# A change to a kernel

A Trainium2 kernel in raw Bass. Each change is traced through the code before it is run; then its result is given, and at the end why.

## The inputs

From the reference program:

~~~python
D_MODEL = 1024
BATCH = 1
SEQ = 512
DEPTH = 1
NSA_HEADS = 8
NSA_KV_HEADS = 2
NSA_GROUP = NSA_HEADS // NSA_KV_HEADS
HEAD_DIM = 64
CMP_BLOCK = 32
CMP_STRIDE = 16
CMP_HIDDEN = 256
SEL_BLOCK = 64
SEL_TOPK = 8
WINDOW = 256
WIN_QBLOCK = 128
FORCE_SCORE = 1.0e4
RET_HEADS = 4
RET_QK_DIM = 64
RET_V_DIM = 128
RET_CHUNK = 128
D_FF = 4 * D_MODEL
ROPE_THETA = 10000.0
EPS = 1e-6
NEG_INF = -1.0e30
NSA_Q_DIM = NSA_HEADS * HEAD_DIM
NSA_KV_DIM = NSA_KV_HEADS * HEAD_DIM
NSA_GATE_DIM = 3 * NSA_HEADS
RET_QK_WIDTH = RET_HEADS * RET_QK_DIM
RET_V_WIDTH = RET_HEADS * RET_V_DIM
MIX_WIDTH = NSA_Q_DIM + RET_V_WIDTH
IN_SIZES = [NSA_Q_DIM, NSA_KV_DIM, NSA_KV_DIM, NSA_KV_DIM, NSA_KV_DIM, NSA_KV_DIM, NSA_KV_DIM,
            NSA_GATE_DIM, RET_QK_WIDTH, RET_QK_WIDTH, RET_V_WIDTH, RET_V_WIDTH]
IN_WIDTH = sum(IN_SIZES)
MLSTM_HEADS = 4
MLSTM_WIDTH = D_MODEL
MLSTM_VDIM = MLSTM_WIDTH // MLSTM_HEADS
MLSTM_QKDIM = MLSTM_VDIM // 2
MLSTM_CONV = 4
MLSTM_CHUNK = 64
def setup_inputs(seed=0):
    out = dict(first_inputs(seed))
    for name, value in second_inputs(seed + 1).items():
        if name != "x":
            out[name + "_2"] = value
    return out
def setup_inputs(seed=0):
    import zlib
    import numpy as np
    out = dict(_drawn_inputs(seed))
    spreads = {}
    factors = {'q_norm_w': 8.0,
     'k_norm_w': 8.0,
     'cmp_pe_k': 30.894,
     'cmp_pe_v': 7.093,
     'ret_norm_w': 3.652}
    for name, (base, spread) in spreads.items():
        noise = np.random.default_rng([zlib.crc32(name.encode()), seed]).standard_normal(out[name].shape)
        drawn = base * np.exp(spread * noise) if base else spread * noise
        out[name] = __import__('jax').numpy.asarray(drawn.astype(out[name].dtype))
    for name, factor in factors.items():
        out[name] = (out[name] * factor).astype(out[name].dtype)
    return out
~~~

## The kernel

This version passes the check below. Parts that the changes do not touch are left out, as marked.

~~~python
import math
from contextlib import ExitStack
import numpy as np
import concourse.bass as bass
from concourse import mybir
F32 = mybir.dt.float32
F32R = mybir.dt.float32r
ALU = mybir.AluOpType
ACT = mybir.ActivationFunctionType
AX = mybir.AxisListType.X
P = 128
S = 512
NT = S // P
# ... lines 14 to 19 left out
RET_H, RET_DK, RET_DV = 4, 64, 128
# ... lines 21 to 24 left out
FF2_GROUPS = [8, 8, 6]
ALPHA = 2.0 ** 0.25
# ... lines 27 to 39 stand in the diff
    return [[0, 1, 2, 3], [4, 5]] if half == 0 else [[0, 1], [2, 3, 4, 5]]
def token_chunks(name, kn):
    return [(f"{name}.{half}.{q}", 4 * len(ks)) for half in range(2) for q, ks in enumerate(token_pieces(kn, half))]
def plan_chunks():
    ch = [(n, 8) for n in WIN] + [("pad0", 8)] + token_chunks("wout", 8)
# ... lines 45 to 60 left out
CHUNKS = plan_chunks()
INDEX = {name: g for g, (name, _) in enumerate(CHUNKS)}
# ... lines 63 to 65 left out
def last_tile(g):
    return (FIRST_BLOCK[g + 1] - 1) // TILE_BLOCKS
# ... lines 68 to 82 left out
def constants():
# ... lines 84 to 111 left out
    decay = np.where(d >= 0, gamma[None, :, None] ** np.maximum(d, 0), 0.0) * RET_DK ** -0.5
    masks = np.concatenate([causal, window, cmp_mask.reshape(P, -1)], 1)
    return {"con": con, "rope": rope.reshape(P, 1024), "masks": masks, "decay": decay.reshape(P, 2048)}
def build(nc, d, out):
    ctx = ExitStack()
    with ctx:
        sems = {}
        def sem(name):
            if name not in sems:
                sems[name] = ctx.enter_context(nc.semaphore(name))
            return sems[name]
# ... lines 123 to 128 left out
        def at(name, shape, off, dt=F32):
            return nc.alloc_sbuf_tensor_at(name, shape, dt, offset=off)
# ... lines 131 to 134 left out
        RING = 6
# ... lines 136 to 138 left out
        offA = region(32768)
        Ahi, Alo = at("Ahi", [P, 8, S], offA, F32R), at("Alo", [P, 8, S], offA + 16384, F32R)
        offB = region(32768)
        Bhi, Blo = at("Bhi", [P, 8, S], offB, F32R), at("Blo", [P, 8, S], offB + 16384, F32R)
        offX = region(16384)
        X = at("X", [P, NT, D], offX)
        offY = region(16384)
# ... lines 146 to 150 left out
        st4 = new("st4", [P, NT, 2, 6])
        nmr = new("nmr", [P, NT])
        mv = new("mv", [P, NT, 2])
        sd = new("sd", [P, NT])
# ... lines 155 to 160 left out
        offF = base[0]
        Fb = [new(f"F{i}", [P, S]) for i in range(2)]
        offR = base[0]
        def c_(name, rows=P):
            a, n = CON[name]
            return con[0:rows, a:a + n]
        def p_(name, i=0, n=1, rows=P):
            a = PAR[name][0] + i
            return par[0:rows, a:a + n]
        ident = c_("ident")
        eps = {"rms": con[:, CON["eps"][0]:CON["eps"][0] + 1], "ln": con[:, CON["eps"][0] + 1:CON["eps"][0] + 2]}
        cur = [offR]
# ... lines 173 to 180 left out
        RQ = rest("RQ", [P, 2, S])
        RK = rest("RK", [P, 2, S])
        RG = rest("RG", [P, 4, S])
        VT = rest("VT", [P, 2, NT, P])
        RV = rest("RV", [P, NT, 4, P])
# ... lines 186 to 193 left out
        vc2 = at("vc2", [P, 2, S], offY + 4096)
        kcp = [at("kcp", [P, 16, 2, NCMP], offY + 8192), at("vcp", [P, 16, 2, NCMP], offY + 8192 + 3968)]
        HK = [rest("HK", [P, 2, 2, NCMP]), rest("HV", [P, 2, 2, NCMP])]
        HVr = rest("HVr", [P, 2, 2, 4, NCMP_PAD])
        KCM = rest("KCM", [P, 2, NCMP_PAD])
# ... lines 199 to 224 stand in the diff
        cur[0] = offU
        offC = cur[0]
        adaw = [rest(f"adaw{i}", [P, D]) for i in range(3)]
        cB = rest("cB", [P, D])
        offX8 = cur[0]
# ... lines 230 to 256 left out
        cur[0] = offR
# ... lines 258 to 261 left out
        cur[0] = offU
# ... lines 263 to 273 left out
        cur[0] = offU
# ... lines 275 to 287 left out
        TRI = [0, 512, 896, 1152]
# ... lines 289 to 305 left out
        def full(name):
            pool, b, k = product[name]
            return sem(f"full_{pool}{b}"), k
        def taken(name):
            pool, b, k = product[name]
            return sem(f"free_{pool}{b}"), k
        def bank_of(name):
            pool, b, _ = product[name]
            return pools[pool][b]
# ... lines 315 to 317 left out
            def did(self, name):
                self.given[name] = self.given.get(name, 0) + 1
                return self.given[name]
            def due(self, name, k=1):
                self.waited[name] = self.waited.get(name, 0) + k
                return self.waited[name]
        @block.tensor
        def _(pe):
            T = Count()
            def bank(pool):
                n = used[pool]
                b, k = n % len(pools[pool]), n // len(pools[pool])
                if k:
                    pe.wait_ge(sem(f"free_{pool}{b}"), k)
                used[pool] += 1
                return pools[pool][b], (pool, b, k + 1)
            def done(ins, name, where):
                ins.then_inc(sem(f"full_{where[0]}{where[1]}"), 1)
                product[name] = where
            def blocks_of(ps, name, hi, lo, ks):
                g = INDEX[name]
                kn = CHUNKS[g][1]
                for k in ks:
                    b = FIRST_BLOCK[g] + k
                    t, c = b // TILE_BLOCKS, b % TILE_BLOCKS
                    if c % 4 == 0:
                        pe.wait_ge(sem("lo_split"), 4 * t + c // 4 + 1)
                    wh, wl = (w[t % 2][:, c * P:(c + 1) * P] for w in (whi, wlo))
                    pe.matmul(ps[:], wh, hi[:, k], start=(k == 0), stop=False)
                    pe.matmul(ps[:], wh, lo[:, k], start=False, stop=False)
                    ins = pe.matmul(ps[:], wl, hi[:, k], start=False, stop=(k == kn - 1))
                return ins
# ... lines 350 to 360 left out
            def turn(name, srcs, pool="T", width=P, rows=P, cols=P):
                ps, where = bank(pool)
                for i, s in enumerate(srcs):
                    ins = pe.transpose(ps[0:cols, i * width:i * width + rows], s, ident[0:rows, 0:rows])
                done(ins, name, where)
# ... lines 366 to 369 left out
            def token_gemm(name, hi, lo, kn, ready, turns=False, s=None):
# ... lines 371 to 400 left out
                def run(q, i):
                    ks = (first, second)[q]
# ... lines 403 to 433 left out
            def post1(n, c):
                if n in NORMED:
                    pe.wait_ge(*taken(n))
                    ps, where = bank("T")
                    done(pe.matmul(ps[:], c_("mean64"), SQ[:], start=True, stop=True), f"ssq_{n}", where)
                elif n in TURNED:
                    pe.wait_ge(*taken(n))
                    if n == "gate":
                        turn_gate(n, c)
                    else:
                        turn(f"turn_{n}", [F4[c % 4][:, i * P:(i + 1) * P] for i in range(NT)])
# ... lines 445 to 483 left out
            def compressed_scores(i):
                if i == 0:
                    pe.wait_ge(*taken("kcmp"))
                for g in range(GROUPS):
                    ps, where = bank("T")
                    for r in range(REP):
                        ins = pe.matmul(ps[:, r * NCMP_PAD:(r + 1) * NCMP_PAD],
                                        Q[64 * g:64 * g + 64, r, i * P:(i + 1) * P],
                                        KCM[64 * g:64 * g + 64, g, :], start=True, stop=True)
                    done(ins, f"cs{i}.{g}", where)
# ... lines 494 to 502 stand in the diff
                    post1(WIN[c - 1], c - 1)
                if c >= 2:
                    post2(WIN[c - 2], c - 2)
                if c in (11, 12):
                    hidden(c - 11)
                elif c == 14:
                    hidden_turn(0)
                    hidden_turn(1)
                elif c == 15:
# ... lines 512 to 526 stand in the diff
                i, hh, b = UNITS[u]
                g, r = divmod(hh, REP)
                k0, nk = keys(i, b)
                ps, where = bank("T")
                done(pe.matmul(ps[:, 0:nk * P], Q[64 * g:64 * g + 64, r, i * P:(i + 1) * P],
# ... lines 532 to 538 left out
            def pair_values(u):
# ... lines 540 to 551 left out
                for j in range(nk):
                    for g in range(GROUPS):
                        ins = pe.matmul(o[g], VT[:, b, k0 + j, g * DH:(g + 1) * DH], PT[(u + g) % RING][:, j, :],
                                        start=False, stop=(b == 1 and j == nk - 1))
                        if j == nk - 1:
                            if r == REP - 1 and b == 1 and g == 1:
                                done(ins, f"o{i}", obank[1])
                            else:
                                ins.then_inc(sem("pv_done"), 1)
            for u in range(0, len(UNITS) + 6, 2):
# ... lines 562 to 592 stand in the diff
                    if g == 0 and j == 0:
                        gemm_pair(["up0.0", "up0.1"])
                    elif g or j > 1:
                        gemm(f"up{g}.{j}", Ahi, Alo)
# ... lines 597 to 624 left out
            def run_outputs(half):
# ... lines 626 to 630 left out
                ks = range(8 * half, 8 * half + 8)
# ... lines 632 to 657 left out
            def mlstm_values(h):
# ... lines 659 to 661 left out
                for i in range(NT):
                    ps, where = bank("O" if i < 2 else "T")
                    for j in range(i + 1):
                        at_ = [0, 512, 896, 1152][j] + (i - j) * P
# ... lines 666 to 723 left out
                    pe.wait_ge(sem("B_ready"), T.due("B_ready", 8))
# ... lines 725 to 744 left out
        def _(act):
            A = Count()
            split = [0]
            def hi_upto(t):
                while split[0] <= min(t, NTILES - 1):
                    n = split[0]
                    act.wait_ge(sem(f"raw_in{n % RAW}"), 16 * (n // RAW + 1))
                    if n >= 2:
                        pool, b, k = product[CHUNKS[last_chunk_of_tile(n - 2)][0]]
                        act.wait_ge(sem(f"full_{pool}{b}"), k)
                    act.activation(whi[n % 2][:], raw[n % RAW][:], ACT.Copy).then_inc(sem("hi_split"), 1)
                    split[0] += 1
# ... lines 757 to 763 left out
                act.activation(sdx[:, i:i + 1], v_, ACT.Sqrt, bias=eps[e_]).then_inc(sem("sd_ready"), 1)
# ... lines 765 to 812 left out
            def a_post1(n, c):
                if n in NORMED:
                    act.wait_ge(*full(f"ssq_{n}"))
                    ps = bank_of(f"ssq_{n}")
                    if NORMED.index(n):
                        act.wait_ge(sem("rs_used"), A.due("rs_used"))
                    ins = act.activation(RS[:], ps[:], ACT.Sqrt, bias=eps["rms"])
                    ins.then_inc(taken(f"ssq_{n}")[0], 1)
                elif n in TURNED:
                    act.wait_ge(*full(f"turn_{n}"))
                    ps = bank_of(f"turn_{n}")
                    if n == "gate":
                        ins = act.activation(GT[:], ps[:, 0:96].rearrange("p (i c) -> p i c", i=NT), ACT.Copy)
                    elif n[0] == "v":
                        ins = act.activation(VT[:, "sw".index(n[1])], ps[:].rearrange("p (i c) -> p i c", i=NT),
                                             ACT.Copy)
                    else:
                        ins = act.activation(RV[:, :, int(n[2])], ps[:].rearrange("p (i c) -> p i c", i=NT),
                                             ACT.Copy)
                    ins.then_inc(taken(f"turn_{n}")[0], 1)
            def c_exp(i):
                act.wait_ge(sem("cs_ready"), A.due("cs_ready"))
                if i >= 2:
                    act.wait_ge(*full(f"ct{i - 2}"))
                act.activation(cP[i % 2][:], cS[i % 2][:], ACT.Exp, scale=DH ** -0.5).then_inc(sem("ce_ready"), 1)
                act.wait_ge(sem("ce_ready"), A.did("ce_ready"))
            def c_turned(i):
                act.wait_ge(*full(f"ct{i}"))
                act.activation(cT[:, i], bank_of(f"ct{i}")[:, 0:2 * P].rearrange("p (a b) -> p a b", a=2), ACT.Copy)\
                   .then_inc(taken(f"ct{i}")[0], 1)
            for c, n in enumerate(WIN):
                ps = take(n)
                f = F4[c % 4]
                if c >= 4:
                    old = WIN[c - 4]
                    if old in ROPED:
                        act.wait_ge(sem("roped"), ROPED.index(old) + 1)
                    elif old in TURNED:
                        act.wait_ge(*full(f"turn_{old}"))
                if n in NORMED:
                    if NORMED.index(n):
                        act.wait_ge(*full(f"ssq_{NORMED[NORMED.index(n) - 1]}"))
# ... lines 855 to 862 left out
                elif n[:2] == "rg":
                    act.activation(RG[:, int(n[2])], ps[:], ACT.Silu).then_inc(taken(n)[0], 1)
                else:
# ... lines 866 to 889 stand in the diff
                        rows = slice(32 * r, 32 * r + 32)
# ... lines 891 to 901 stand in the diff
                    for t, src in ((kc2, K[:, 0]), (vc2, VC[:])):
                        for g in range(2):
# ... lines 904 to 912 stand in the diff
                    act.wait_ge(*full(f"pt{u - RING}"))
                n = keys(UNITS[u][0], UNITS[u][2])[1] * P
                act.activation(Pr[u % RING][:, 0:n], sS[u % RING][:, 0:n], ACT.Exp, scale=-1.0,
                                      bias=NM[:, u:u + 1], accum_out=SUM[:, u:u + 1]).then_inc(sem("e_done"), 1)
                act.wait_ge(sem("e_done"), A.did("e_done"))
            def pts(u):
# ... lines 919 to 921 left out
                if u >= RING:
                    act.wait_ge(*values_done(u - RING))
                act.activation(PT[u % RING][:, 0:nk], ps[:, 0:nk * P].rearrange("p (a b) -> p a b", a=nk),
                                      ACT.Copy).then_inc(taken(f"pt{u}")[0], 1)
            for u in range(len(UNITS) + 4):
                if u < len(UNITS):
# ... lines 928 to 937 stand in the diff
            act.activation(cB[:], cB[:], ACT.Silu).then_inc(sem("cB_ready"), 1)
            act.wait_ge(sem("cB_ready"), A.did("cB_ready"))
            act.activation(s16[:, 0], p_("ldt", 0, 16), ACT.Exp).then_inc(sem("s5_a"), 1)
# ... lines 941 to 1052 left out
                act.wait_ge(sem("rvar_ready"), A.due("rvar_ready"))
                act.activation(sd[:], sd[:], ACT.Sqrt).then_inc(sem("sd_ready"), 1)
                act.wait_ge(sem("sd_ready"), A.did("sd_ready"))
# ... lines 1056 to 1144 left out
            for n in range(DC):
                for x, nm, fn, bias in [(1, "gv", ACT.Copy, None), (2, "gg", ACT.Sigmoid, None),
# ... lines 1147 to 1150 left out
                    kw = {"bias": p_(bias, n)} if bias else {}
# ... lines 1152 to 1163 left out
                   .then_inc(sem("sd_ready"), 1)
# ... lines 1165 to 1211 left out
        def _(dve):
            v = Count()
            tt, ts, stt = dve.tensor_tensor, dve.tensor_scalar, dve.scalar_tensor_tensor
            def half_stats(i, x):
                dve.bn_stats(st4[:, i, x, :], X[:, i, x * S:(x + 1) * S]).then_inc(sem("dve_step"), 1)
                dve.wait_ge(sem("dve_step"), v.did("dve_step"))
# ... lines 1218 to 1220 left out
                    ins.then_inc(sem("dve_step"), 1)
                    dve.wait_ge(sem("dve_step"), v.did("dve_step"))
# ... lines 1223 to 1226 left out
                dve.wait_ge(sem("sd_ready"), v.due("sd_ready"))
                ins = dve.reciprocal(sd[:, i:i + 1], sdx[:, i:i + 1])
                if not rms:
                    ins.then_inc(sem("dve_step"), 1)
                    dve.wait_ge(sem("dve_step"), v.did("dve_step"))
# ... lines 1232 to 1240 left out
                dve.tensor_copy(h, f).then_inc(sem("dve_step"), 1)
                dve.wait_ge(sem("dve_step"), v.did("dve_step"))
# ... lines 1243 to 1264 left out
                    ins.then_inc(sem("dve_step"), 1)
                    dve.wait_ge(sem("dve_step"), v.did("dve_step"))
# ... lines 1267 to 1278 left out
            def split_to(hi, lo, f, name):
                dve.tensor_copy(hi, f).then_inc(sem("dve_step"), 1)
                dve.wait_ge(sem("dve_step"), v.did("dve_step"))
                tt(lo, f, rd(hi), ALU.subtract).then_inc(sem(name), 1)
                dve.wait_ge(sem(name), v.did(name))
# ... lines 1284 to 1301 left out
                tt(o, f[:], rope[:, 0], ALU.mult).then_inc(sem("dve_step"), 1)
                dve.wait_ge(sem("dve_step"), v.did("dve_step"))
                tt(Fb[0][:], ps[:], rope[:, 1], ALU.mult).then_inc(taken(f"rot_{n}")[0], 1)
                dve.wait_ge(*taken(f"rot_{n}"))
                tt(o, o, Fb[0][:], ALU.add).then_inc(sem("roped"), 1)
                dve.wait_ge(sem("roped"), v.did("roped"))
            def blocks_of(w):
                src, pe_ = ((kc2, "pek"), (vc2, "pev"))[w]
                view = src[:].rearrange("p g (n l) -> p l g n", l=16)
                for half in range(2):
                    for l in range(8):
                        lp = half * 8 + l
                        ins = ts(kcp[w][:, lp], view[:, 2 * l, :, half:half + NCMP], p_(pe_, lp), None, ALU.add)
                ins.then_inc(sem("cmp_in"), 1)
                dve.wait_ge(sem("cmp_in"), v.did("cmp_in"))
                if w:
                    dve.memset(VB[:], 0.0).then_inc(sem("vb_zero"), 1)
                    dve.wait_ge(sem("vb_zero"), v.did("vb_zero"))
# ... lines 1320 to 1327 left out
            def cmp_scores(i):
                mb = cm[:, 0, i, :].unsqueeze(1).to_broadcast([P, HEADS, NCMP_PAD])
                c = cS[i % 2]
                for g in range(GROUPS):
                    dve.wait_ge(*full(f"cs{i}.{g}"))
                    ps = bank_of(f"cs{i}.{g}")
                    tt(c[:, 4 * g:4 * g + 4], ps[:, 0:P].rearrange("p (h n) -> p h n", h=REP),
                              mb[:, 4 * g:4 * g + 4], ALU.add).then_inc(taken(f"cs{i}.{g}")[0], 1)
                    dve.wait_ge(*taken(f"cs{i}.{g}"))
                dve.tensor_reduce(m8[0][:], c[:], AX, ALU.max).then_inc(sem("dve_step"), 1)
                dve.wait_ge(sem("dve_step"), v.did("dve_step"))
                tt(c[:], c[:], m8[0][:].unsqueeze(2).to_broadcast([P, HEADS, NCMP_PAD]), ALU.subtract).then_inc(sem("cs_ready"), 1)
                dve.wait_ge(sem("cs_ready"), v.did("cs_ready"))
            def cmp_probs(i):
                m1 = cm[:, 1, i, :].unsqueeze(1).to_broadcast([P, HEADS, NCMP_PAD])
                c = cP[i % 2]
                dve.wait_ge(sem("ce_ready"), v.due("ce_ready"))
                dve.tensor_reduce(m8[1][:], c[:], AX, ALU.add).then_inc(sem("dve_step"), 1)
                dve.wait_ge(sem("dve_step"), v.did("dve_step"))
                dve.reciprocal(m8[2][:], m8[1][:]).then_inc(sem("dve_step"), 1)
                dve.wait_ge(sem("dve_step"), v.did("dve_step"))
                tt(m8[3][:], m8[2][:], GT[:, i, 0:8], ALU.mult)
                tt(c[:], c[:], m1, ALU.mult).then_inc(sem("dve_step"), 1)
# ... lines 1351 to 1357 stand in the diff
                    dve.reciprocal(RS[:], RS[:]).then_inc(sem("dve_step"), 1)
                    dve.wait_ge(sem("dve_step"), v.did("dve_step"))
                    w = p_("qn") if m[0] == "q" else p_("kn", ["kc", "ks", "kw"].index(m))
                    f = F4[(c - 1) % 4]
                    stt(f[:], f[:], w, RS[:], ALU.mult, ALU.mult).then_inc(sem("rope_in"), 1)
                    dve.wait_ge(sem("rope_in"), v.did("rope_in"))
                    dve.sem_inc(sem("rs_used"), 1)
                elif 1 <= c <= len(WIN) and WIN[c - 1] in ROPED:
                    dve.wait_ge(*taken(WIN[c - 1]))
                    dve.sem_inc(sem("rope_in"), 1)
                    v.did("rope_in")
                if c >= 2 and WIN[c - 2] in ROPED:
                    rope_chunk(WIN[c - 2], c - 2)
                if c == 8:
                    dve.memset(KCM[:], 0.0).then_inc(sem("kcm_zero"), 1)
                    dve.memset(HVr[:], 0.0)
# ... lines 1374 to 1388 stand in the diff
                n = keys(i, b)[1] * P
                dve.wait_ge(*full(f"s{u}"))
                ps = bank_of(f"s{u}")
                if u >= RING:
                    dve.wait_ge(sem("e_done"), u - RING + 1)
                m = masks[:, 384 - i * P:384 - i * P + n] if b == 0 else masks[:, 896 + 384 - n:896 + 384]
                dve.tensor_tensor_reduce(sS[u % RING][:, 0:n], ps[:, 0:n], m, -DH ** -0.5, -NEG, ALU.add, ALU.min,
                                                NM[:, u:u + 1]).then_inc(taken(f"s{u}")[0], 1)
                dve.wait_ge(*taken(f"s{u}"))
            def gated(u):
# ... lines 1399 to 1401 left out
                if u % 2 == 0:
                    dve.wait_ge(sem("e_done"), u + 2)
                    dve.reciprocal(MX[:, u:u + 2], SUM[:, u:u + 2]).then_inc(sem("dve_step"), 1)
                    dve.wait_ge(sem("dve_step"), v.did("dve_step"))
# ... lines 1406 to 1409 left out
            def mixed(i):
# ... lines 1411 to 1414 left out
                dve.tensor_copy(Bhi[:, 0:4, cols], o4).then_inc(sem("dve_step"), 1)
                dve.wait_ge(sem("dve_step"), v.did("dve_step"))
                tt(Blo[:, 0:4, cols], o4, rd(Bhi[:, 0:4, cols]), ALU.subtract).then_inc(taken(f"o{i}")[0], 1)
                dve.wait_ge(*taken(f"o{i}"))
# ... lines 1419 to 1424 stand in the diff
                if u >= 10 and (u - 10) % 16 == 15:
                    mixed((u - 10) // 16)
# ... lines 1427 to 1480 stand in the diff
                    add_token(name, 0, i)
                    half_stats(i, 0)
# ... lines 1483 to 1507 left out
                tt(c16(1), lre, c16(0), ALU.mult).then_inc(sem("dve_step"), 1)
                dve.wait_ge(sem("dve_step"), v.did("dve_step"))
                tt(c16(2), lim, c16(0), ALU.mult).then_inc(sem("s5_d"), 1)
                dve.wait_ge(sem("s5_d"), v.did("s5_d"))
                ts(c16(8), c16(2), 1.0 / (2 * math.pi), ROUND, ALU.mult, ALU.add).then_inc(sem("dve_step"), 1)
                dve.wait_ge(sem("dve_step"), v.did("dve_step"))
                ts(c16(8), c16(8), ROUND, None, ALU.subtract).then_inc(sem("dve_step"), 1)
                dve.wait_ge(sem("dve_step"), v.did("dve_step"))
# ... lines 1516 to 1519 left out
                    stt(c16(2), c16(8), -k, c16(2), ALU.mult, ALU.add).then_inc(sem("dve_step"), 1)
                    dve.wait_ge(sem("dve_step"), v.did("dve_step"))
                ts(c16(5), c16(2), math.pi - 1e-6, -math.pi + 1e-6, ALU.min, ALU.max).then_inc(sem("dve_step"), 1)
                dve.wait_ge(sem("dve_step"), v.did("dve_step"))
                stt(c16(6), c16(5), -1.0, c16(5), ALU.mult, ALU.max).then_inc(sem("dve_step"), 1)
                dve.wait_ge(sem("dve_step"), v.did("dve_step"))
# ... lines 1526 to 1529 left out
                tt(ar1, mag, co, ALU.mult).then_inc(sem("dve_step"), 1)
                dve.wait_ge(sem("dve_step"), v.did("dve_step"))
                ts(ar1, ar1, 1.0, None, ALU.subtract).then_inc(sem("dve_step"), 1)
                dve.wait_ge(sem("dve_step"), v.did("dve_step"))
                tt(ai, mag, si, ALU.mult).then_inc(sem("dve_step"), 1)
                dve.wait_ge(sem("dve_step"), v.did("dve_step"))
                tt(den, lre, lre, ALU.mult).then_inc(sem("dve_step"), 1)
                dve.wait_ge(sem("dve_step"), v.did("dve_step"))
                tt(t1, lim, lim, ALU.mult).then_inc(sem("dve_step"), 1)
                dve.wait_ge(sem("dve_step"), v.did("dve_step"))
                tt(den, den, t1, ALU.add).then_inc(sem("dve_step"), 1)
                dve.wait_ge(sem("dve_step"), v.did("dve_step"))
                dve.reciprocal(den, den).then_inc(sem("dve_step"), 1)
                dve.wait_ge(sem("dve_step"), v.did("dve_step"))
                for z, (a, b_, op) in ((zr, (ar1, ai, ALU.add)), (zi, (ai, ar1, ALU.subtract))):
                    tt(t1, a, lre, ALU.mult).then_inc(sem("dve_step"), 1)
                    dve.wait_ge(sem("dve_step"), v.did("dve_step"))
                    tt(t2, b_, lim, ALU.mult).then_inc(sem("dve_step"), 1)
                    dve.wait_ge(sem("dve_step"), v.did("dve_step"))
                    tt(z, t1, t2, op).then_inc(sem("dve_step"), 1)
                    dve.wait_ge(sem("dve_step"), v.did("dve_step"))
                    tt(z, z, den, ALU.mult).then_inc(sem("dve_step"), 1)
                    dve.wait_ge(sem("dve_step"), v.did("dve_step"))
                dve.tensor_copy(pw[:, 0, 0], co).then_inc(sem("dve_step"), 1)
                dve.wait_ge(sem("dve_step"), v.did("dve_step"))
                dve.tensor_copy(pw[:, 0, 1], si).then_inc(sem("dve_step"), 1)
                dve.wait_ge(sem("dve_step"), v.did("dve_step"))
            def s5_squares(m0, m1):
                for m in range(m0, m1):
                    tt(t1, pw[:, m, 0], pw[:, m, 0], ALU.mult).then_inc(sem("dve_step"), 1)
                    dve.wait_ge(sem("dve_step"), v.did("dve_step"))
                    tt(t2, pw[:, m, 1], pw[:, m, 1], ALU.mult).then_inc(sem("dve_step"), 1)
# ... lines 1562 to 1642 left out
            def s5_out(h):
                shape = [P, S5_PAIRS // 2, STEPS, S5_C]
                ks = slice(8 * h, 8 * h + 8)
# ... lines 1646 to 1767 left out
            def run_states(half):
                ks = slice(8 * half, 8 * half + 8)
# ... lines 1770 to 2003 left out
        def _(sp):
            L = Count()
            def tiles(a, b):
                pairs = (b - a) // 2
                if a >= RAW and pairs > 2:
                    with sp.Fori(0, pairs) as pair:
                        for x in range(2):
                            slot = (a + x) % RAW
                            sp.wait_ge(sem("lo_split"), pair * 8 + 4 * (a + x - RAW + 1))
# ... lines 2013 to 2015 left out
                for t in range(a, b):
                    if t >= RAW:
                        sp.wait_ge(sem("lo_split"), 4 * (t - RAW + 1))
                    sp.dma_start(raw[t % RAW][:], d["ws"][t]).then_inc(sem(f"raw_in{t % RAW}"), 16)
# ... lines 2020 to 2022 left out
            for i in range(NT):
                sp.dma_start(X[:, i, :], xv[i]).then_inc(sem(f"x_in{i}"), 16)
                if i == 0:
                    sp.dma_start(con[:], d["con"]).then_inc(sem("con_in"), 16)
                    sp.dma_start(par[:], d["par"]).then_inc(sem("par_in"), 16)
                    tiles(0, 1)
            tiles(1, 2)
            for w, nm in enumerate(("w1k", "w1v")):
# ... lines 2031 to 2051 stand in the diff
                    sp.wait_ge(*full(f"xT1.{i}.{x}"))
            for x in range(2):
                sp.dma_start(bri[x][:], d[["bre", "bim"][x]].rearrange("p (a b) -> p a b", a=16))\
                  .then_inc(sem("s5_in"), 16)
            for t in range(48):
                if t % 2 == 0:
                    tiles(n_out + t // 2, n_out + t // 2 + 1)
                if t >= 3:
                    sp.wait_ge(sem("ada_used"), t - 2)
# ... lines 2061 to 2064 left out
            for i in range(NT):
                for x in range(2):
                    sp.wait_ge(*full(f"xT2.{i}.{x}"))
# ... lines 2068 to 2072 left out
            sp.wait_ge(sem("A_ready"), 24)
            sp.dma_start(Fb[1][:], d["skip"]).then_inc(sem("s5_in"), 16)
# ... lines 2075 to 2103 left out
def stream_weights(w):
    sizes = [512] + [128] * 6 + [24, 256, 256, 512, 512]
    off = np.concatenate([[0], np.cumsum(sizes)])
# ... lines 2107 to 2115 left out
    def of(name):
# ... lines 2117 to 2129 left out
        if name[:2] in ("wo", "dn", "mi", "fd"):
            base, half, q = name.split(".")
            half, ks = int(half), token_pieces(6 if base == "fd2" else 8, int(half))[int(q)]
# ... lines 2133 to 2225 left out
~~~

## The check

Each version is built for the chip and then run in the instruction-level simulator with its race detector on. The run must end, and the outputs must be finite and agree with the reference within bounds. A version can fail by a data race, a semaphore race, a deadlock, NaN or inf, wrong values, a read of memory that it has not written, or a refusal by the build. The simulator fills memory that was never written with NaN and refuses most reads of bytes that still belong to an earlier tile.

## Change 1, to the kernel above

~~~diff
--- before.py
+++ after.py
@@ -27,13 +27,14 @@
 RMS_EPS, LN_EPS = 1e-6, 1e-5
 NEG = -1.0e30
 ROUND = 12582912.0
-WIN = (["kc", "vc", "q0", "q1", "q2", "q3", "ks", "kw", "vs", "vw", "gate", "rq0", "rq1", "rk0", "rk1"]
-       + [f"rg{i}" for i in range(4)] + [f"rv{i}" for i in range(4)])
+WIN = (["kc", "vc", "q0", "q1", "q2", "q3", "ks", "kw", "vs", "vw", "gate",
+       "rq0", "rk0", "rv0", "rq1", "rk1", "rv1", "rg0", "rv2", "rg1", "rv3", "rg2", "rg3"])
 NORMED = [n for n in WIN if n in ("kc", "ks", "kw") or (n[0] == "q" and n != "gate")]
 ROPED = [n for n in WIN if n in NORMED or n[:2] in ("rq", "rk")]
 TURNED = [n for n in WIN if n in ("vs", "vw", "gate") or n[:2] == "rv"]
 SPILLED = [f"{nm}{n}" for nm in ("xm", "om", "ga", "gb") for n in range(DC)]
 HEAD_AT = [12, 17, 22, 27]
+RET_AT = [15, 17, 19, 21]
 def token_pieces(kn, half):
     if kn == 8:
         return [[0, 1, 2, 3], [4, 5, 6, 7]]
@@ -199,26 +200,21 @@
         w2k = rest("w2k", [P, 2, P])
         w2v = rest("w2v", [P, 2, DH])
         m8 = [rest(f"m8{i}", [P, 8]) for i in range(4)]
+        offS = cur[0]
         cS = [rest(f"cS{i}", [P, HEADS, NCMP_PAD]) for i in range(2)]
+        SUM, MX, NM = (at(n, [P, 64], offS + 256 * i) for i, n in enumerate(("SUM", "MX", "NM")))
         cP = [rest(f"cP{i}", [P, HEADS, NCMP_PAD]) for i in range(2)]
         HS = [at(f"HS{i}", [P, CMP_HID], offB + 1024 * i) for i in range(2)]
         cT = at("cT", [P, NT, 2, P], offB + 8192)
         masks = at("masks", [P, 1536], offB + 24576)
         VB = at("VB", [P, 2, REP, DH], offY)
-        o = offX
-        SUM = at("SUM", [P, 64], o + 13824)
-        MX = at("MX", [P, 64], o + 14080)
-        NM = at("NM", [P, 64], o + 14336)
-        o = offA
-        decay = at("decay", [P, 4, S], o + 6144)
-        sS = [at(f"sS{i}", [P, S], [o + 14336 + 2048 * i, offX, offY + 2048, offY + 4096][max(0, i - 2)])
-              for i in range(RING)]
-        Pr = [at(f"Pr{i}", [P, S], [o + 20480 + 2048 * i, offX + 2048, offY + 6144, offY + 8192][max(0, i - 2)])
-              for i in range(RING)]
-        PT = [at(f"PT{i}", [P, NT, P], [o + 26624 + 2048 * i, offF + 2048, offY + 10240, offY + 12288][max(0, i - 2)])
-              for i in range(RING)]
-        RW = [at(f"RW{i}", [P, 1280], o + 14336 + 5120 * i) for i in range(2)]
-        YN = at("YN", [P, NT, P], o + 14336 + 10240)
+        decay = at("decay", [P, 4, S], offB + 16384)
+        RW = [at(f"RW{i}", [P, 1280], offY + 2048 + 5120 * i) for i in range(2)]
+        YN = at("YN", [P, NT, P], offY + 12288)
+        turns_at = [offA + 2048 * i for i in range(16)] + [offF + 2048, offY + 14336]
+        sS = [at(f"sS{i}", [P, S], turns_at[i]) for i in range(RING)]
+        Pr = [at(f"Pr{i}", [P, S], turns_at[RING + i]) for i in range(RING)]
+        PT = [at(f"PT{i}", [P, NT, P], turns_at[2 * RING + i]) for i in range(RING)]
         cur[0] = offR
         ctab, stab, dec = (rest(n, [P, S5_PAIRS, RUN]) for n in ("ctab", "stab", "dec"))
         offU = cur[0] + 4096
@@ -494,9 +490,43 @@
             def compressed_turn(i):
                 pe.wait_ge(sem("cp_ready"), T.due("cp_ready"))
                 turn(f"ct{i}", [cP[i % 2][:, 4 * g:4 * g + 4, :].rearrange("p a b -> p (a b)") for g in range(2)])
+            def retention_scores(h):
+                k, off = divmod(h, 2)
+                rows = slice(64 * off, 64 * off + 64)
+                pe.wait_ge(sem("roped"), ROPED.index(f"rk{k}") + 1)
+                for j in range(NT):
+                    ps, where = bank("T")
+                    done(pe.matmul(ps[:, 0:S - j * P], RK[rows, k, j * P:(j + 1) * P], RQ[rows, k, j * P:S],
+                                   start=True, stop=True), f"rs{h}.{j}", where)
+            def retention_values(h):
+                pe.wait_ge(*taken(f"turn_rv{h}"))
+                pe.wait_ge(sem("rw_ready"), T.due("rw_ready", NT))
+                ps, where = bank("O")
+                for i in range(NT):
+                    for j in range(i + 1):
+                        at_ = TRI[j] + (i - j) * P
+                        ins = pe.matmul(ps[:, i * P:(i + 1) * P], RW[h % 2][:, at_:at_ + P], RV[:, j, h, :],
+                                        start=(j == 0), stop=(j == i))
+                done(ins, f"ry{h}", where)
+            def retention_turn(h):
+                pe.wait_ge(sem("yn_ready"), T.due("yn_ready"))
+                turn(f"mixT{4 + h}", [YN[:, i, :] for i in range(NT)])
+            def retention_step(c):
+                for h, b in enumerate(RET_AT):
+                    if c == b:
+                        retention_scores(h)
+                    elif c == b + 1:
+                        retention_values(h)
+                    elif c == b + 3 and h < RET_H - 1:
+                        retention_turn(h)
             for c, n in enumerate(WIN):
                 if c == 0:
                     gemm_pair(WIN[0:2])
+                elif c >= RET_AT[0]:
+                    ps, where = bank("G")
+                    blocks_of(ps, n, Ahi, Alo, range(4))
+                    retention_step(c)
+                    done(blocks_of(ps, n, Ahi, Alo, range(4, 8)), n, where)
                 elif c >= 2:
                     gemm(n, Ahi, Alo)
                 if c >= 1:
@@ -512,15 +542,10 @@
                     compressed_keys()
                 elif c == 16:
                     compressed_values()
-                elif c in (17, 18):
-                    compressed_scores(2 * c - 34)
-                    compressed_scores(2 * c - 33)
-                elif c in (19, 20):
+                if 17 <= c < 21:
+                    compressed_scores(c - 17)
+                if 19 <= c < 23:
                     compressed_turn(c - 19)
-                elif c == 22:
-                    compressed_turn(2)
-            post1(WIN[-1], len(WIN) - 1)
-            compressed_turn(3)
             product["pad0"] = product[WIN[-1]]
             pe.wait_ge(*taken("vcmp"))
             def scores(u):
@@ -562,31 +587,13 @@
                 if u < len(UNITS):
                     scores(u)
                     scores(u + 1)
+                if u == 2:
+                    retention_turn(RET_H - 1)
                 if 4 <= u < len(UNITS) + 4:
                     probs(u - 4)
                     probs(u - 3)
                 if u >= 6:
                     pair_values(u - 6)
-            for h in range(RET_H + 2):
-                if h < RET_H:
-                    c, off = divmod(h, 2)
-                    rows = slice(64 * off, 64 * off + 64)
-                    for j in range(NT):
-                        ps, where = bank("T")
-                        done(pe.matmul(ps[:, 0:S - j * P], RK[rows, c, j * P:(j + 1) * P], RQ[rows, c, j * P:S],
-                                       start=True, stop=True), f"rs{h}.{j}", where)
-                if h >= 2:
-                    pe.wait_ge(sem("yn_ready"), T.due("yn_ready"))
-                    turn(f"mixT{2 + h}", [YN[:, i, :] for i in range(NT)], "G")
-                if 1 <= h <= RET_H:
-                    pe.wait_ge(sem("rw_ready"), T.due("rw_ready", NT))
-                    ps, where = bank("O")
-                    for i in range(NT):
-                        for j in range(i + 1):
-                            at_ = [0, 512, 896, 1152][j] + (i - j) * P
-                            ins = pe.matmul(ps[:, i * P:(i + 1) * P], RW[(h - 1) % 2][:, at_:at_ + P],
-                                            RV[:, j, h - 1, :], start=(j == 0), stop=(j == i))
-                    done(ins, f"ry{h - 1}", where)
             token_gemm("wout", Bhi, Blo, 8, "B_ready", True, 1)
             for g, kg in enumerate(FF1_GROUPS):
                 for j in range(kg):
@@ -866,24 +873,27 @@
                     act.activation(f[:], ps[:], ACT.Copy).then_inc(taken(n)[0], 1)
                 if c >= 1:
                     a_post1(WIN[c - 1], c - 1)
+                if c - 1 in RET_AT:
+                    act.wait_ge(sem("rvar_ready"), A.due("rvar_ready"))
+                    act.activation(sd[:], sd[:], ACT.Sqrt).then_inc(sem("sd_ready"), 1)
                 if c == 13:
                     for w in range(2):
                         act.wait_ge(*full(f"hid{w}"))
                         ps_ = bank_of(f"hid{w}")
                         act.activation(HS[w][0:2 * NCMP, :], ps_[0:2 * NCMP, 0:CMP_HID], ACT.Silu)\
                            .then_inc(taken(f"hid{w}")[0], 1)
-                elif c == 15:
+                elif c == 14:
                     for w in range(2):
                         act.wait_ge(*full(f"hidT{w}"))
                         act.activation(HK[w][:].rearrange("p h a b -> p h (a b)"),
                                        bank_of(f"hidT{w}")[:, 0:128].rearrange("p (h c) -> p h c", h=2)[:, :, 0:2 * NCMP],
                                        ACT.Copy).then_inc(taken(f"hidT{w}")[0], 1)
-                elif c == 16:
+                elif c == 15:
                     act.wait_ge(*full("kcmp"))
                     act.wait_ge(sem("kcm_zero"), A.due("kcm_zero"))
                     act.activation(KCM[:, :, 0:NCMP], bank_of("kcmp")[:, 0:2 * NCMP].rearrange("p (a b) -> p a b", a=2),
                                    ACT.Copy).then_inc(taken("kcmp")[0], 1)
-                elif c == 17:
+                elif c == 16:
                     act.wait_ge(*full("vcmp"))
                     act.wait_ge(sem("vb_zero"), A.due("vb_zero"))
                     for r in range(REP):
@@ -891,11 +901,10 @@
                         ins = act.activation(VB[rows, :, r, :],
                                              bank_of("vcmp")[rows, 0:P].rearrange("p (a b) -> p a b", a=2), ACT.Copy)
                     ins.then_inc(taken("vcmp")[0], 1)
-                elif c in (18, 19):
-                    c_exp(c - 18)
-                elif c in (20, 21):
-                    c_exp(c - 18)
-                    c_turned(c - 20)
+                if 17 <= c < 21:
+                    c_exp(c - 17)
+                if 19 <= c < 23:
+                    c_turned(c - 19)
                 if n == "q2":
                     act.wait_ge(*taken("vc"))
                     act.wait_ge(sem("roped"), 1)
@@ -904,9 +913,7 @@
                             act.dma_start(t[0:64, g, :], src[64 * g:64 * g + 64, :]).then_inc(sem("two_rows"), 16)
                             act.dma_start(t[64:128, g, 0:S - 1], src[64 * g:64 * g + 64, 1:S])\
                                .then_inc(sem("two_rows"), 16)
-            a_post1(WIN[-1], len(WIN) - 1)
-            c_turned(2)
-            c_turned(3)
+            hi_upto(last_tile(INDEX["wout.0.1"]))
             def exps(u):
                 act.wait_ge(*taken(f"s{u}"))
                 if u >= RING:
@@ -928,10 +935,6 @@
                     exps(u)
                 if u >= 4:
                     pts(u - 4)
-            for h in range(RET_H):
-                act.wait_ge(sem("rvar_ready"), A.due("rvar_ready"))
-                act.activation(sd[:], sd[:], ACT.Sqrt).then_inc(sem("sd_ready"), 1)
-                act.wait_ge(sem("sd_ready"), A.did("sd_ready"))
             through("wout")
             normed_out(1, last_tile(INDEX["wout.1.1"]) + 1)
             act.wait_ge(sem("cB_in"), A.due("cB_in", 16))
@@ -1351,7 +1354,55 @@
                 dve.wait_ge(sem("dve_step"), v.did("dve_step"))
                 tt(c[:], c[:], m8[3][:].unsqueeze(2).to_broadcast([P, HEADS, NCMP_PAD]), ALU.mult).then_inc(sem("cp_ready"), 1)
                 dve.wait_ge(sem("cp_ready"), v.did("cp_ready"))
+            def decayed(h):
+                for j in range(NT):
+                    dve.wait_ge(*full(f"rs{h}.{j}"))
+                    ps = bank_of(f"rs{h}.{j}")
+                    n = S - j * P
+                    a = TRI[j]
+                    tt(RW[h % 2][:, a:a + n], ps[:, 0:n], decay[:, h, 0:n], ALU.mult).then_inc(taken(f"rs{h}.{j}")[0], 1)
+                    dve.wait_ge(*taken(f"rs{h}.{j}"))
+                    dve.sem_inc(sem("rw_ready"), 1)
+            def group_norm(h):
+                dve.wait_ge(*full(f"ry{h}"))
+                ps = bank_of(f"ry{h}")
+                for i in range(NT - 1):
+                    dve.bn_stats(st4[:, i, 0, :], ps[:, i * P:(i + 1) * P])
+                dve.bn_stats(st4[:, NT - 1, 0, :], ps[:, (NT - 1) * P:]).then_inc(sem("dve_step"), 1)
+                dve.wait_ge(sem("dve_step"), v.did("dve_step"))
+                for i in range(NT - 1):
+                    dve.bn_aggr(mv[:, i, :], st4[:, i, 0, :])
+                dve.bn_aggr(mv[:, NT - 1, :], st4[:, NT - 1, 0, :]).then_inc(sem("dve_step"), 1)
+                dve.wait_ge(sem("dve_step"), v.did("dve_step"))
+                ts(sd[:], mv[:, :, 1], RMS_EPS, None, ALU.add).then_inc(sem("rvar_ready"), 1)
+                dve.wait_ge(sem("rvar_ready"), v.did("rvar_ready"))
+                dve.wait_ge(sem("sd_ready"), v.due("sd_ready"))
+                dve.reciprocal(sd[:], sd[:]).then_inc(sem("dve_step"), 1)
+                dve.wait_ge(sem("dve_step"), v.did("dve_step"))
+                if h:
+                    dve.wait_ge(*full(f"mixT{3 + h}"))
+                for i in range(NT):
+                    ins = ts(YN[:, i, :], ps[:, i * P:(i + 1) * P], mv[:, i, 0:1], sd[:, i:i + 1],
+                             ALU.subtract, ALU.mult)
+                    if i == NT - 1:
+                        ins.then_inc(taken(f"ry{h}")[0], 1)
+                        dve.wait_ge(*taken(f"ry{h}"))
+                dve.sem_inc(sem("yn_ready"), 1)
+            def retention_out(h):
+                dve.wait_ge(*full(f"mixT{4 + h}"))
+                ps = bank_of(f"mixT{4 + h}")
+                dve.wait_ge(*taken(f"rg{h}"))
+                stt(RG[:, h], ps[:], p_("retn", h), RG[:, h], ALU.mult, ALU.mult).then_inc(taken(f"mixT{4 + h}")[0], 1)
+                dve.wait_ge(*taken(f"mixT{4 + h}"))
             for c, n in enumerate(WIN + ["", ""]):
+                if c == RET_AT[0]:
+                    dve.wait_ge(sem("decay_in"), v.due("decay_in", 16))
+                if c in RET_AT:
+                    decayed(RET_AT.index(c))
+                if c - 3 in RET_AT[:-1]:
+                    retention_out(RET_AT.index(c - 3))
+                if c - 1 in RET_AT:
+                    group_norm(RET_AT.index(c - 1))
                 if 1 <= c <= len(WIN) and WIN[c - 1] in NORMED:
                     m = WIN[c - 1]
                     dve.wait_ge(*taken(f"ssq_{m}"))
@@ -1374,15 +1425,14 @@
                     dve.wait_ge(sem("two_rows"), v.due("two_rows", 8 * 16))
                 if c in (8, 10):
                     blocks_of((c - 8) // 2)
-                if c == 16:
+                if c == 15:
                     hidden_rows()
-                if c in (18, 19, 20, 21):
-                    if c == 18:
-                        dve.wait_ge(sem("mask_in"), v.due("mask_in", 16))
-                    cmp_scores(c - 18)
-                    if c > 18:
-                        cmp_probs(c - 19)
-            cmp_probs(NT - 1)
+                if c == 17:
+                    dve.wait_ge(sem("mask_in"), v.due("mask_in", 16))
+                if 18 <= c < 22:
+                    cmp_probs(c - 18)
+                if 17 <= c < 21:
+                    cmp_scores(c - 17)
             dve.wait_ge(*taken("turn_rv3"))
             def score_max(u):
                 i, hh, b = UNITS[u]
@@ -1419,6 +1469,8 @@
             for u in range(len(UNITS) + 10):
                 if u < len(UNITS):
                     score_max(u)
+                if u == 3:
+                    retention_out(RET_H - 1)
                 if u % 2 and 3 <= u < len(UNITS) + 3:
                     gated(u - 3)
                     gated(u - 2)
@@ -1427,54 +1479,8 @@
             for c in range(4):
                 dve.sem_inc(sem("B_ready"), 1)
                 v.did("B_ready")
-            dve.wait_ge(sem("decay_in"), v.due("decay_in", 16))
-            def decayed(h):
-                for j in range(NT):
-                    dve.wait_ge(*full(f"rs{h}.{j}"))
-                    ps = bank_of(f"rs{h}.{j}")
-                    n = S - j * P
-                    a = [0, 512, 896, 1152][j]
-                    tt(RW[h % 2][:, a:a + n], ps[:, 0:n], decay[:, h, 0:n], ALU.mult).then_inc(taken(f"rs{h}.{j}")[0], 1)
-                    dve.wait_ge(*taken(f"rs{h}.{j}"))
-                    dve.sem_inc(sem("rw_ready"), 1)
-            def group_norm(h):
-                dve.wait_ge(*full(f"ry{h}"))
-                ps = bank_of(f"ry{h}")
-                for i in range(NT - 1):
-                    dve.bn_stats(st4[:, i, 0, :], ps[:, i * P:(i + 1) * P])
-                dve.bn_stats(st4[:, NT - 1, 0, :], ps[:, (NT - 1) * P:]).then_inc(sem("dve_step"), 1)
-                dve.wait_ge(sem("dve_step"), v.did("dve_step"))
-                for i in range(NT - 1):
-                    dve.bn_aggr(mv[:, i, :], st4[:, i, 0, :])
-                dve.bn_aggr(mv[:, NT - 1, :], st4[:, NT - 1, 0, :]).then_inc(sem("dve_step"), 1)
-                dve.wait_ge(sem("dve_step"), v.did("dve_step"))
-                ts(sd[:], mv[:, :, 1], RMS_EPS, None, ALU.add).then_inc(sem("rvar_ready"), 1)
-                dve.wait_ge(sem("rvar_ready"), v.did("rvar_ready"))
-                dve.wait_ge(sem("sd_ready"), v.due("sd_ready"))
-                dve.reciprocal(sd[:], sd[:]).then_inc(sem("dve_step"), 1)
-                dve.wait_ge(sem("dve_step"), v.did("dve_step"))
-                if h:
-                    dve.wait_ge(*full(f"mixT{3 + h}"))
-                for i in range(NT):
-                    ins = ts(YN[:, i, :], ps[:, i * P:(i + 1) * P], mv[:, i, 0:1], sd[:, i:i + 1],
-                             ALU.subtract, ALU.mult)
-                    if i == NT - 1:
-                        ins.then_inc(taken(f"ry{h}")[0], 1)
-                        dve.wait_ge(*taken(f"ry{h}"))
-                dve.sem_inc(sem("yn_ready"), 1)
-            def retention_out(h):
-                dve.wait_ge(*full(f"mixT{4 + h}"))
-                ps = bank_of(f"mixT{4 + h}")
-                stt(Fb[0][:], ps[:], p_("retn", h), RG[:, h], ALU.mult, ALU.mult).then_inc(taken(f"mixT{4 + h}")[0], 1)
-                dve.wait_ge(*taken(f"mixT{4 + h}"))
-                split_to(Bhi[:, 4 + h], Blo[:, 4 + h], Fb[0][:], "B_ready")
-            for h in range(RET_H + 2):
-                if h < RET_H:
-                    decayed(h)
-                if h >= 2:
-                    retention_out(h - 2)
-                if 1 <= h <= RET_H:
-                    group_norm(h - 1)
+            for h in range(RET_H):
+                split_to(Bhi[:, 4 + h], Blo[:, 4 + h], RG[:, h], "B_ready")
             dve.sem_inc(sem("mix_done"), 1)
             def rows_of(name, s):
                 for i in range(NT):
@@ -2031,21 +2037,22 @@
                 sp.dma_start(w1[w][:], d[nm].rearrange("p (a b) -> p a b", a=16)).then_inc(sem("w1_in"), 16)
             sp.wait_ge(sem("norm_rows"), L.due("norm_rows", NT))
             sp.dma_start(rope[:], d["rope"].rearrange("p (a b) -> p a b", a=2)).then_inc(sem("rope_tab"), 16)
-            n_win = last_tile(INDEX[WIN[-1]]) + 2
+            n_win = last_tile(INDEX[WIN[-1]]) + 3
             for x, (t, nm) in enumerate(((w2k, "w2k"), (w2v, "w2v"))):
                 sp.dma_start(t[:], d[nm].rearrange("p (a b) -> p a b", a=2)).then_inc(sem("w2_in"), 16)
             tiles(2, 11)
             for w in range(2):
                 sp.wait_ge(*full(f"hid{w}"))
             sp.dma_start(masks[:], d["masks"]).then_inc(sem("mask_in"), 16)
+            sp.dma_start(decay[:], d["decay"].rearrange("p (a b) -> p a b", a=4)).then_inc(sem("decay_in"), 16)
             tiles(11, n_win)
-            sp.wait_ge(*full(WIN[-1]))
-            sp.dma_start(decay[:], d["decay"].rearrange("p (a b) -> p a b", a=4)).then_inc(sem("decay_in"), 16)
-            sp.wait_ge(sem("mix_done"), L.due("mix_done"))
+            sp.wait_ge(sem("roped"), len(ROPED))
+            sp.wait_ge(*full("turn_rv3"))
             for i in range(NT):
                 sp.dma_start(X[:, i, :], xv[i]).then_inc(sem("x_again"), 16)
             n_out = last_tile(INDEX["wout.1.1"]) + 2
             tiles(n_win, n_out)
+            sp.wait_ge(sem("mix_done"), L.due("mix_done"))
             sp.dma_start(cB[:], d["c"].partition_broadcast(P)).then_inc(sem("cB_in"), 16)
             for i in range(NT):
                 for x in range(2):
~~~

### Trace

1. Hunks in order.
- `WIN` is reordered and `RET_AT = [15, 17, 19, 21]` is added.
- Layout: `SUM/MX/NM` alias `cS`; `decay` goes to offB+16384; `RW`, `YN` go to offY; `sS/Pr/PT` use 18 slots in offA, offF+2048 and offY+14336.
- PE: retention helpers run inside the projection loop, between halves of a gemm; compressed scores and turns move; the old retention loop goes; `retention_turn(3)` runs at u=2, and `mixT` moves from pool G to T.
- ACT: the retention Sqrt moves into the loop without its own wait; compressed steps shift one chunk earlier; `hi_upto` is added before the units.
- DVE: `decayed`, `group_norm`, `retention_out` move in; gating is in place in `RG`; the splits come last.
- SP: `n_win` is +3, `decay` loads after `masks`, X reloads before `mix_done`, and cB loads after it.

2. Indices. The new order is kc0 vc1 q0..q3 2-5 ks6 kw7 vs8 vw9 gate10 rq0 11, rk0 12, rv0 13, rq1 14, rk1 15, rv1 16, rg0 17, rv2 18, rg1 19, rv3 20, rg2 21, rg3 22. That is 23 names, as before. `ROPED` has 11 entries, with rk0 at 8 and rk1 at 10. Weight packing in `stream_weights` goes through names (`of(name)`); its ordering lines are left out.

3. Are the retention inputs ready? Scores 0 at c=15 wait for roped >= 9, which DVE gives at its c=14 after PE's `post2` at c=14. Scores 2 at c=19 need 11, given at DVE c=17. Values h run at 16, 18, 20, 22 after `taken(turn_rv h)`: rv0 is taken at ACT c=14, rv1 at 17, rv2 at 19, rv3 at 21. Every one precedes its use.

4. Does the chain cycle at c=15 and 16? PE c=15 puts rs0.0..3 in T banks. Earlier T products are turn_rv0 and hidT (ACT c=14) and rot_rk0 (DVE c=14), whose consumers need nothing later from PE. DVE c=15 waits `decay_in`, which SP issues after `full(hid0/1)`, products of PE c=11 and 12. `decayed(0)` frees the banks. At c=16 PE waits for four `rw_ready`, then writes ry0. DVE `group_norm(0)` raises `rvar_ready` and waits `sd_ready`; ACT raises that after `take(rv1)`, which needs only the rest of PE's gemm 16. It does not cycle.

5. The compressed steps share those trips. hidT is made at PE c=14 and copied at ACT c=14. `hidden_rows` runs at DVE c=15, kcmp at PE and ACT c=15, vcmp at PE and ACT c=16. The zero memsets come at DVE c=8 and 10. At c=17 cs0 is consumed by DVE after `decayed(1)` and `rope_chunk(rk1)`, and ACT exponentiates. At c=18 `cmp_probs(0)` uses ce 1, then `cmp_scores(1)` runs. At c=19 `ct0` needs cp 1, from DVE c=18; `c_exp(2)` waits `full(ct0)`, given at PE c=19. At c=22 `ct3` needs cp 4, from DVE c=21, which needs ce 4 from ACT c=20. All directions point backward.

6. A middle trip, c=18. PE does mixT4 (yn 1, from DVE c=16), then ry1. DVE does `retention_out(0)`, waiting mixT4 and `taken(rg0)` from ACT c=17, then `group_norm(1)`, whose wait on mixT4 protects YN. ACT at c=18 reuses F4[2], old name rq1, roped >= 10 from DVE c=16, then does the Sqrt before `c_exp(1)`. PE's next T demand at c=19 is four banks; mixT4 and cs1 are released by DVE c=18 without PE c=19. No hang here either.

7. Last trips. At c=22 PE does mixT6 and ry3; DVE does `retention_out(2)` (rg2, ACT c=21) and `group_norm(3)`. `retention_turn(3)` is at PE u=2 after s0..s3, and its consumer at DVE u=3 comes after `score_max(3)`. s4 follows mixT7 on PE, and DVE reaches `score_max(4)` after it. ry3 is released before the first `pair_values` at u=6. The removed final `post1` concerned rv3; the last name is now rg3, which is not in `TURNED`, and rv3's turn falls at c=21.

8. Does dropping the ACT wait `A.did("sd_ready")` disturb counts? DVE's `v.due("sd_ready")` and ACT's increments keep their pairing. A later ACT `did` wait may ask for a smaller value, all of its increments being ACT's own. The in-place Sqrt on `sd` is fenced by DVE's `sd_ready` wait before the reciprocal and by the next `rvar_ready`.

9. Y region bytes. VB 0..2048, RW0 2048..7168, RW1 7168..12288, YN 12288..14336, PT5 14336..16384. RW0 meets vc2 (4096..8192), last read by DVE at c=10, with `cmp_in` waited. RW1 meets kcp[0] (8192..12160) and YN meets vcp (12160..16128), read by PE `hidden` at c=11 and 12; DVE writes after `full(rs1.0)` or `full(ry0)`, and matmuls complete in program order per the Trainium skill's TensorE page. RW0's second write waits `full(rs2.j)`, behind ry0. `TRI` ends at 1152+128 = 1280, the row width.

10. B region. decay 16384..24576 lies against masks at 24576..30720 without overlap; whatever of w1 was there is finished at `full(hid)`. `mixed` later writes Blo[:, 0:4] over decay, read last by DVE at c=21 with a completed wait. cT (8192..12288) and masks are overwritten only by the splits after all units. `B_ready` still totals 4+4 = 8.

11. A region. The 16 slots cover Ahi and Alo. The first write, sS[0], follows `full(s0)`, issued by PE after every gemm that reads A. PT[4] on `Fb[1]` is a place a PT slot had before; rope uses `Fb[0]`.

12. SUM, MX, NM fill 768 of cS[0]'s 1024 bytes. ACT's last read, `c_exp(2)`, is covered by DVE's `ce_ready` wait in `cmp_probs(2)`, before `score_max(0)` writes NM. ACT's first SUM write waits `taken(s0)`.

13. X reload during the units: can it strike a live tenant? SP waits `roped` >= 11 and `full(turn_rv3)`, so rope tables, norm scratch and the last F4 read are over. rg chunks write RG directly. sS[3], Pr[3] and SUM/MX/NM have left X. The placement of F4, GT and others is in left-out lines, so a long-lived tenant such as GT cannot be excluded from print.

14. Weights. The last WIN tile is (184-1)//16 = 11 if a tile holds 16 blocks, as four `lo_split` per tile suggests, so n_win = 14. `hi_upto(13)` waits raw tile 13, loaded by `tiles(11, 14)` before the X waits, and the product of pad0, which is rg3. `tiles(14, 17)` has one pair, so no `Fori`. SP then may stall until wout progresses, but the units and wout need nothing it holds back; cB is wanted only after `through("wout")`. cB still waits `mix_done`, protecting RG and RV, if cB shares bytes with both.

15. In-place `stt` on RG: same indices in and out, one PSUM input and one SBUF input, legal on VectorE. The split reads RG after `taken(mixT)` waits. The interleaved gemm keeps its bank: other matmuls go to T or O banks, so the Trainium skill's PSUM rule on a second start in one bank is not touched, and `start=(k == 0)` occurs once.

16. Weighing: no printed line yields a fault. The riskiest new access is the early DMA into X, closed by `sp.wait_ge(sem("roped"), len(ROPED))` and `full("turn_rv3")`, with hidden tenants the residual doubt. The forecast is that the version passes.

Verdict before the run: it passes the check (chance of passing: 80 in 100).

### Result

The version passed the check. It also gave the right result on a Trainium2 chip.

## Why change 1 passed

A near version failed with a data race:

~~~text
RaceCondition: Single-core race (core 0)
WRITE(cB_149) without proper synchronization with prior op READ(RG_81) which is DVE instruction #475, but this WRITE is only synchronized with DVE instructions through #467. The current op is SDMA packets on HWDGE queue of SP (qSPDynamicHW) engines 0,1,2,3,4,5,6,7,8,9,10,11,12,13,14,15 (#34 on engine 0).
Prior Instruction I-11230 : DVE TensorTensor wait:S[dve_step]>=106 out=[dt.float32r@Blo_58_set+3584:[[4096, 128], [1, 512]]] in=[dt.float32@RG_81_set+1536:[[2048, 128], [1, 512]], dt.float32@Bhi_57_set+3584:[[4096, 128], [1, 512]]] op=AluOpType.subtract  update:S[B_ready]++1
[cut]
~~~

From that version to this one:

~~~diff
--- before.py
+++ after.py
@@ -1482,4 +1482,5 @@
             for h in range(RET_H):
                 split_to(Bhi[:, 4 + h], Blo[:, 4 + h], RG[:, h], "B_ready")
+            dve.sem_inc(sem("mix_done"), 1)
             def rows_of(name, s):
                 for i in range(NT):
@@ -2052,4 +2053,5 @@
             n_out = last_tile(INDEX["wout.1.1"]) + 2
             tiles(n_win, n_out)
+            sp.wait_ge(sem("mix_done"), L.due("mix_done"))
             sp.dma_start(cB[:], d["c"].partition_broadcast(P)).then_inc(sem("cB_in"), 16)
             for i in range(NT):
~~~

The place most easily broken is the end of RG's life. Before the change, `retention_out` wrote its product to `Fb[0]` and split it at once. Now each gated head stays in `RG[:, h]` until the final loop `split_to(Bhi[:, 4 + h], Blo[:, 4 + h], RG[:, h], "B_ready")`, while SP loads X and wout tiles earlier and then loads cB.

In the near version nothing stood between `tiles(n_win, n_out)` and the cB load. Its message names WRITE(cB_149) against READ(RG_81) by DVE instruction #475. That is the subtract of head 3: RG at +1536 into Blo at +3584. The write was synchronized with DVE only through #467.

Here `dve.sem_inc(sem("mix_done"), 1)` follows the last split, and each split ends in `dve.wait_ge(sem(name), v.did(name))`. The increment therefore comes after the RG reads have completed. `sp.wait_ge(sem("mix_done"), L.due("mix_done"))` stands directly before the cB DMA on the same issuing queue.

The X reload no longer needs `mix_done`: `sS[3]`, `Pr[3]` and SUM/MX/NM have left offX, and SP waits for the last rope and for `full("turn_rv3")`. The rule comes from the message and the code: a DMA that overwrites bytes which another engine reads must be issued behind a wait for a signal that follows the completion of their last read.

The trace in hindsight. The forecast was right. Step 14 decided it: "cB still waits `mix_done`, protecting RG and RV". The message confirms the RG half; cB does not share bytes with RV.

Step 16 ranked the X reload as riskiest, whereas the near version's run broke at cB.

Among the steps that rested on left-out lines or a guess: 2 (weight packing), 10 (w1's place), 13 (tenants of X) and 14 (blocks per tile). The pass settles, for this simulator's race detector, the doubt of step 13 about a live tenant in X, and the retention interleaving of steps 3 to 7 did not hang. The right result on the chip agrees.

To carry over. When results are left in a buffer for a later split and DMA loads are hoisted, find every later tensor that shares that buffer's bytes. Check that its load waits on a signal raised after the last deferred read has completed.
